# A change to a kernel

A Trainium2 kernel in raw Bass. Each change is traced through the code before it is run; then its result is given, and at the end why.

## The inputs

From the reference program:

~~~python
D_MODEL = 1024
BATCH = 1
SEQ = 512
DEPTH = 2
HEAD_DIM = 64
GRID_W = 64
NA_HEADS = 4
NA_WIN_ROWS = 8
NA_WIN_COLS = 16
DIL_HEADS = 6
DIL_PATTERNS = ((128, 1), (512, 4), (2048, 16))
DIL_Q_BLOCK = 128
CONV_CH = 384
CONV_WIDTH = 31
ROPE_THETA = 10000.0
NORM_EPS = 1e-6
NEG_INF = -1e30
NA_W = NA_HEADS * HEAD_DIM
DIL_W = DIL_HEADS * HEAD_DIM
D_MIX = NA_W + DIL_W + CONV_CH
D_IN = 4 * NA_W + 4 * DIL_W + 3 * CONV_CH
kernel_name = "hybrid_na_dilated_conformer_block"
_drawn_inputs = setup_inputs
def setup_inputs(seed: int = 0) -> dict:
    key = jax.random.key(seed)
    ks = jax.random.split(key, 13)
    f32 = jnp.float32
    x = jax.random.normal(ks[0], (BATCH, SEQ, D_MODEL), f32)
    norm_g = 1.0 + 0.01 * jax.random.normal(ks[1], (DEPTH, D_MODEL), f32)
    w_in = jax.random.normal(ks[2], (DEPTH, D_MODEL, D_IN), f32) * D_MODEL ** -0.5
    na_rpb = 0.02 * jax.random.normal(ks[3], (DEPTH, NA_HEADS, 2 * NA_WIN_ROWS - 1, 2 * NA_WIN_COLS - 1), f32)
    conv_w = jax.random.normal(ks[4], (DEPTH, CONV_WIDTH, CONV_CH), f32) * CONV_WIDTH ** -0.5
    conv_b = 0.01 * jax.random.normal(ks[5], (DEPTH, CONV_CH), f32)
    conv_ln_g = 1.0 + 0.01 * jax.random.normal(ks[6], (DEPTH, CONV_CH), f32)
    conv_ln_b = 0.01 * jax.random.normal(ks[7], (DEPTH, CONV_CH), f32)
    pw_w = jax.random.normal(ks[8], (DEPTH, CONV_CH, CONV_CH), f32) * CONV_CH ** -0.5
    pw_b = 0.01 * jax.random.normal(ks[9], (DEPTH, CONV_CH), f32)
    w_out = jax.random.normal(ks[10], (DEPTH, D_MIX, D_MODEL), f32) * D_MIX ** -0.5
    final_g = 1.0 + 0.01 * jax.random.normal(ks[11], (D_MODEL,), f32)
    return {"x": x, "norm_g": norm_g, "w_in": w_in, "na_rpb": na_rpb, "conv_w": conv_w,
            "conv_b": conv_b, "conv_ln_g": conv_ln_g, "conv_ln_b": conv_ln_b, "pw_w": pw_w,
            "pw_b": pw_b, "w_out": w_out, "final_g": final_g}
def setup_inputs(seed=0):
    import zlib
    import numpy as np
    out = dict(_drawn_inputs(seed))
    spreads = {}
    factors = {'norm_g': 8.0,
     'na_rpb': 8.0,
     'conv_b': 8.0,
     'conv_ln_g': 8.0,
     'conv_ln_b': 8.0,
     'pw_b': 8.0,
     'final_g': 5.652}
    for name, (base, spread) in spreads.items():
        noise = np.random.default_rng([zlib.crc32(name.encode()), seed]).standard_normal(out[name].shape)
        drawn = base * np.exp(spread * noise) if base else spread * noise
        out[name] = __import__('jax').numpy.asarray(drawn.astype(out[name].dtype))
    for name, factor in factors.items():
        out[name] = (out[name] * factor).astype(out[name].dtype)
    return out
~~~

## The kernel

This version passes the check below. Parts that the changes do not touch are left out, as marked.

~~~python
from contextlib import ExitStack
import numpy as np
import concourse.bass as bass
from concourse import mybir
F32 = mybir.dt.float32
F32R = mybir.dt.float32r
ALU = mybir.AluOpType
ACT = mybir.ActivationFunctionType
P = 128
SEQ = 512
D = 1024
DEPTH = 2
GRID_W = 64
ROWS = SEQ // GRID_W
HD = 64
NA_HEADS, DIL_HEADS = 4, 6
WIN_COLS = 16
PATTERNS = ((128, 1), (512, 4), (2048, 16))
CLASSES = PATTERNS[1][1]
REACH = PATTERNS[0][0] // 2
CONV_CH = 384
TAPS = 31
HALO = TAPS // 2
EPS = 1e-6
NEG = -1e30
KD = D // P
CT = CONV_CH // P
QT = SEQ // P
IN_TILES = [("cb", 0), ("bq", 0), ("ca", 0), ("bk", 0), ("cb", 1), ("ca", 1), ("bq", 1), ("cb", 2), ("bk", 1),
# ... lines 30 to 34 left out
PART_AT = {"aq": 0, "ak": 256, "av": 512, "ag": 768, "bq": 1024, "bk": 1408, "bv": 1792, "bg": 2176,
           "ca": 2560, "cb": 2944, "cg": 3328}
N_IN = len(IN_TILES)
PRE = 9
N_CH = N_IN + CT + KD
SPL = 5
RAW = 4
AHEAD = SPL - 2
CAST_AHEAD = SPL - 1
RAW_AHEAD = AHEAD + RAW
assert N_CH % SPL == 0
def by_engines(c):
    return c < PRE
PAIRS = 5
DPAIRS = DIL_HEADS // 2
UPP = 8
UNITS = PAIRS * UPP
LAG = 2
PROBS = LAG + 2
SLOTS = UNITS + LAG + 1
DUNITS = DPAIRS * UPP
LOCAL, BATCH = UNITS - DUNITS, 4
Y_OF_PAIR = [2, 3, 4, 0, 1]
K_ORDER = [2, 3, 4, 0, 5, 6, 7, 1]
NAW = 32
NA_LO = [0, 8, 24, 32]
NKEY = ROWS * NAW
BLK = 32
NA_STEP = P // 2
NA_BLOCKS = (SEQ - P) // NA_STEP + 1
PCLS = P // CLASSES
NEAR = 2 * P
DKEY = NEAR + P
NEAR_LO = [min(max(P * b - REACH, 0), SEQ - NEAR) // CLASSES for b in range(QT)]
assert BLK == PCLS and all(d == 1 or d % CLASSES == 0 for _, d in PATTERNS)
BIASES, BIAS_RING, BIAS_AT = UNITS - DUNITS, 6, 14
PREP = 8 + CT * TAPS + 4 * CT
P_G, P_W, P_B = 0, 8, 8 + CT * TAPS
P_LG, P_LB, P_PB = P_B + CT, P_B + 2 * CT, P_B + 3 * CT
TOGETHER = 2
PARTS = [(0, 0, 2), (1, 0, 2), (0, 2, 5), (1, 2, 5), (0, 5, KD), (1, 5, KD), (2, 0, KD // 2), (2, KD // 2, KD)]
FIRST = 3
ON_SCALAR = 1
PARTS_AT = {0: [0], 1: [1], 2: [2, 3], 5: [4, 5], KD: [6, 7]}
X_GROUPS = [(0, 1), (1, 2), (2, 3), (3, 5), (5, 6), (6, 8)]
X_ORDER = [list(range(KD))] + [[2, 3, 4, 0, 5, 6, 1, 7]] * (DEPTH - 1)
WARM = 10
EARLY = RAW_AHEAD
SUMS = [(0, 1, 0), (2, 3, 0), (4, 5, 0), (0, 2, 2), (6, 7, 0), (4, 6, 5), (0, 4, 6)]
COL_HALF, BC_HALF = (5, 2), (6, 3)
X_LATE = 6
W_BEFORE_Y = [1, 2]
LN_SUM, LN_MEAN, LN_COL, LN_BC, LN_SILU = 24, 25, 28, 30, 31
def taps_in(c=None, n=None):
    if c is not None:
        if c < IN_TILES.index(("ca", 0)):
            return 0
        return 3 if c < PRE - 1 else 2
    if n <= UPP // 2:
        return 2
    return 3 if n <= 12 else 4
def unit(n):
    return n // UPP, n % 2, (n % UPP) // 2
def build(nc, xT, w_in, w_pw, w_out, prm, gfin, nabias, lncnt, rope, out):
    with ExitStack() as ctx:
        def sb(name, shape, dt=F32):
            return ctx.enter_context(nc.sbuf_tensor(name, shape, dt))
        def bank(name):
            return ctx.enter_context(nc.psum_tensor(name, [P, SEQ], F32))
        def sem(name):
            return ctx.enter_context(nc.semaphore(name))
# ... lines 106 to 117 left out
        v_way = nc.dram_tensor("v_way", (DEPTH, PAIRS, BLK, P // BLK, CLASSES * NA_BLOCKS * BLK), F32, kind="Internal").ap()
# ... lines 119 to 129 left out
        sq = sb("sq", [P, 2, SEQ])
        zs, zsw = sq[:, 0, :], sq[:, 1, :]
# ... lines 132 to 163 left out
        swap_in = sem("swap_in")
# ... lines 165 to 179 left out
        acc_free = sem("acc_free")
# ... lines 181 to 188 left out
        t2_ready = sem("t2_ready")
# ... lines 190 to 221 left out
        MISC_COL, MISC_BC = 0, 1
        MISC_MEAN, MISC_LCOL, MISC_LBC = 2, 3, 4
        MISC_L = 5
        PAIRS_BEFORE = [0, 0, 2, 3, 3]
        USES_BEFORE = [2, 2, 3, 5, 5]
        ROPES = 2 * DPAIRS
        ADD_L = (KD - 1) + 2 * (CT - 1)
        LN_ADDS = KD - 1 + CT - 1
        SQ_L = KD + CT
        STEPS = CT * (TAPS + 1)
        ACC0 = N_CH + 2
        def chunk_src(l, c):
            if c < N_IN:
                return w_in[l, c], KD
            if c < N_IN + CT:
                return w_pw[l, c - N_IN], CT
            return w_out[l, c - N_IN - CT], KD
        def landed(l, c):
            return 16 * sum(not by_engines(d % N_CH) for d in range(c % SPL, N_CH * l + c + 1, SPL))
        def nth(l, c):
            return sum(by_engines(d % N_CH) == by_engines(c) for d in range(N_CH * l + c + 1))
        def nth_split(l, c):
            return nth(l, c) - FIRST
        def part_of(i):
            c, first, end = PARTS[i]
            return c, slice(first, end)
        def part_with(c, k):
            return next(i for i, (d, first, end) in enumerate(PARTS) if d == c and first <= k < end) + 1
        def rows_of(c):
            return CT if N_IN <= c < N_IN + CT else KD
        def follows(l, c):
            l, c = (l, c) if c < N_CH else (l + 1, c - N_CH)
            return (l, c) if l < DEPTH else None
        def gate_at(c):
            return 2 * (c - PRE) + 2
        TH_SEQ = [key for _, _, key in sorted(
            [(LN_SILU + 2 * j, 0, ("ln", j)) for j in range(CT)] +
            [(gate_at(c), 1, t) for c, t in enumerate(IN_TILES) if t[0][1] == "g"])]
        TH_L = len(TH_SEQ)
        Y_OF_GATE = {"ag": 0, "bg": 2, "cg": 5}
        def emptied(l, c):
            return ACC0 + N_CH * l + c + 1
        def x_tile(l, k):
            return emptied(l - 1, N_IN + CT + k)
        def bank_of(c):
            return sc[c % 2] if c in (2, 3) else acc[c % 2]
        def v_tile(g):
            return IN_TILES.index(("bv", g) if g < DPAIRS else ("av", g - DPAIRS))
        def rope_of(c):
            kind, j = IN_TILES[c]
            return 2 * j + (kind == "bk") if kind in ("bq", "bk") else None
        def taps_first(c):
            return c in SUM_AT and rope_of(SUM_AT[c]) == 2
        def sum_at(c):
            return c + (2 if c < PRE else 1)
        SUM_AT = {sum_at(c): c for c, t in enumerate(IN_TILES) if t[0] in ("bq", "bk")}
        def tile_at(n):
            return PRE + n // 2, n % 2 == 1
        ROW_BANKS = [tuple(sc), (acc[0], acc[1], tp, misc)]
        ROW_PARTS = [(0, [0]), (0, [1]), (0, [2]), (0, [3]), (1, [0]), (1, [1]), (1, [2, 3])]
        LAST_PAIR = ROW_PARTS[2]
        LAST = DEPTH - 1
        OUT0 = N_IN + CT
        ROOTS = 2 * DEPTH
        QUADS = P // BLK
        V_STORED = 16 * QUADS
        def v_moves(g):
            return 2 * QUADS if g < DPAIRS else QUADS
        def v_landed(l, g):
            pairs = [(m, p) for m in range(l + 1) for p in range(PAIRS) if p % 2 == g % 2 and (m, p) <= (l, g)]
            return sum(16 * v_moves(p) for _, p in pairs)
        V_STORES = {2: 0, 12: 1, 16: 2, 23: 3, 31: 4}
        V_LOADS = {3: 0, 13: 1, 17: 2, 24: 3, 36: 4}
        X_TILES = [(0, KD // 2), (KD // 2, KD)]
        BY_SP = [QUADS // 2] * (LOCAL // BATCH - 1) + [QUADS - 1]
        P_MOVES = {30 + 4 * q + i: (q, i) for q in range(LOCAL // BATCH) for i in range(QUADS)}
        P_MOVED, P_MOVED_TOO = ([16 * QUADS * n for n in BY_SP], [16 * QUADS * (QUADS - n) for n in BY_SP])
        PV_LOCAL = 39
        X_BLOCKS = {26: 0}
        X_MOVES = {27 + i: (0, i) for i in range(QUADS)}
        X_MOVED = 16 * QUADS * QUADS
        def by_chunk(t):
            return t.rearrange("p (r m t) -> p r m t", r=CLASSES, t=BLK)
        def v_columns(g):
            return CLASSES * NA_BLOCKS * BLK if g < DPAIRS else SEQ
        def by_class(t):
            return t.rearrange("p (r a) -> p r a", r=CLASSES)
        def in_order(t):
            return t.rearrange("p (a r) -> p r a", r=CLASSES)
        def near_block(b, half):
            first, odd = divmod(NEAR_LO[b] + PCLS * half, PCLS)
            return first + (QT if odd else 0)
        def na_block(b, half):
            return ROWS * NA_LO[b] // NA_STEP + 2 * half
        def p_of(n):
            if n < DUNITS:
                return prob[:, n % PROBS, 0:DKEY]
            return prob[:, :, :].rearrange("p r t -> p (r t)")[:, NKEY * (n % BATCH):NKEY * (n % BATCH + 1)]
        def p_turned(q):
            return vs[:, 0:2 * SEQ] if q == 2 else (prob[:, 2:4, :], sq, None, zc)[q][:, :, :].rearrange("p r t -> p (r t)")
        def p_there(q):
            return pT[:, :, :, :].rearrange("p r a t -> p (r a t)")[:, BATCH * NKEY * q:BATCH * NKEY * (q + 1)]
        def x_turned(half):
            first, end = X_TILES[half]
            return x[:, first:end, :].rearrange("p k t -> p (k t)").rearrange("p (i b) -> p i b", i=QUADS)
        def row_x(a, half):
            return x_turned(half).rearrange("p i (k a t) -> p k a i t", a=QT, t=BLK)[:, :, a, :, :]
        def by_tile(t):
            return t.rearrange("p (k i t) -> p k i t", i=QUADS, t=BLK)
        def bias_of(m):
            m %= BIAS_RING
            return bias[:, m, :] if m < 2 else gf[:, NKEY * (m - 2):NKEY * (m - 1)]
# ... lines 334 to 336 left out
        def _(sp):
            def load(l, c):
                m = nth(l, c) - 1
                if l and c < RAW:
                    sp.wait_ge(tile_done, N_CH * (l - 1) + N_IN + CT + c + 1)
                elif RAW <= m < RAW + FIRST:
                    sp.wait_ge(part_lo, part_with(m - RAW, KD - 1))
                elif m >= RAW + FIRST:
                    sp.wait_ge(lo_ready, m - RAW + 1 - FIRST)
                sp.dma_start(raw[:, m % RAW, :, :], w_in[l, c]).then_inc(raw_in[m % RAW], 16)
            def load_next(l, c):
                f = follows(l, c + RAW_AHEAD)
                if f is not None and by_engines(f[1]):
                    load(*f)
            def load_part(i):
                c, part = part_of(i)
                sp.dma_start(raw[:, c, part, :], w_in[0, c][:, part, :]).then_inc(part_in[i], 16)
            def swap(l, r):
                sp.wait_ge(acc_free, emptied(l, IN_TILES.index(("bk" if r % 2 else "bq", r // 2))))
                for h in range(4):
                    o = 32 * (h ^ 1)
                    sp.dma_start(zsw[32 * h:32 * h + 32, :], zs[o:o + 32, :]).then_inc(swap_in, 16)
            def store_v(l, g):
                sp.wait_ge(v_blocks, PAIRS * l + g + 1)
                for i in range(QUADS):
                    n = v_columns(g)
                    sp.dma_start(v_way[l, g, :, i, 0:n], vB[BLK * i:BLK * (i + 1), 0:n]).then_inc(v_stored, 16)
            def load_v(l, g):
                sp.wait_ge(v_stored, V_STORED * (PAIRS * l + g + 1))
                if PAIRS * l + g >= 2:
                    sp.wait_ge(pv_done, PAIRS * l + max(g - 1, 0))
                for j in range(QUADS):
                    to = v[BLK * j:BLK * (j + 1), g % 2]
                    if g < DPAIRS:
                        t = v_way[l, g].rearrange("p i (r c) -> r p i c", r=CLASSES)[j]
                        sp.dma_start(to[:, :, :], t).then_inc(v_moved[g % 2], 16)
                        t = v_way[l, g].rearrange("p i (r m c) -> m p (i r) c", r=CLASSES, c=BLK)[j]
# ... lines 374 to 380 left out
            def move_p(l, q, i):
                sp.wait_ge(p_blocks, LOCAL * l + BATCH * (q + 1))
                sp.wait_ge(pv_done, PAIRS * l + DPAIRS)
                for j in range(BY_SP[q]):
                    sp.dma_start(p_there(q)[BLK * j:BLK * (j + 1), NKEY * i:NKEY * (i + 1)],
                                 p_turned(q)[BLK * i:BLK * (i + 1), NKEY * j:NKEY * (j + 1)]).then_inc(p_moved[q], 16)
            def move_x(half, i):
                n = KD // 2 * QT * BLK
                sp.wait_ge(x_blocks, KD // 2 * (half + 1))
                for j in range(QUADS):
                    sp.dma_start(x_turned(half)[BLK * j:BLK * (j + 1), i, :],
                                 ub[BLK * i:BLK * (i + 1), n * j:n * (j + 1)]).then_inc(x_moved, 16)
            def load_bias(l, b):
                m = BIASES * l + b
                if m >= BIAS_RING:
                    used = m - BIAS_RING
                    sp.wait_ge(m_ready, UNITS * (used // BIASES) + DUNITS + used % BIASES + 1)
                sp.dma_start(bias_of(m), nabias[l, b]).then_inc(bias_in[m % BIAS_RING], 16)
            for i, (first, end) in enumerate(X_GROUPS):
                for pt in PARTS_AT.get(first, ()):
                    if pt != ON_SCALAR:
                        load_part(pt)
                sp.dma_start(x[:, first:end, :], xT[:, first:end, :]).then_inc(x_in[i], 16)
            for pt in PARTS_AT[KD]:
                load_part(pt)
            sp.dma_start(cs[:, :, :], rope).then_inc(const_in, 16)
            load(0, 3)
            sp.dma_start(cnt[:, :], lncnt).then_inc(const_in, 16)
            for c in range(RAW, RAW_AHEAD):
                load(0, c)
            for l in range(DEPTH):
                for c in range(PRE):
                    if (r := rope_of(c)) is not None:
                        swap(l, r)
                    load_next(l, c)
                for n in range(UNITS):
                    c, ends = tile_at(n)
                    if ends and (r := rope_of(c)) is not None:
                        swap(l, r)
                    if BIAS_AT <= n < BIAS_AT + BIAS_RING:
                        load_bias(l, n - BIAS_AT)
                    if DUNITS + 2 <= n < DUNITS + 2 + BIASES - BIAS_RING:
                        load_bias(l, n - DUNITS - 2 + BIAS_RING)
                    if n in V_STORES:
                        store_v(l, V_STORES[n])
                    if n in V_LOADS:
                        load_v(l, V_LOADS[n])
                    if l == LAST and n in X_MOVES:
                        move_x(*X_MOVES[n])
                    if n in P_MOVES:
                        move_p(l, *P_MOVES[n])
                for n in range(UNITS, max(P_MOVES) + 1):
                    move_p(l, *P_MOVES[n])
                if l == LAST:
# ... lines 435 to 451 left out
        def _(pe):
            def products(c, a_hi, a_lo, first=0, end=None, order=None, ready=None, used=None):
                slot, to, K = c % SPL, bank_of(c), rows_of(c)
                end = K if end is None else end
# ... lines 456 to 466 left out
            def open_tile(l, c):
                if l == 0 and c < FIRST:
                    pe.wait_ge(part_lo, part_with(c, 0))
                elif by_engines(c):
                    pe.wait_ge(lo_ready, nth_split(l, c))
                else:
                    pe.wait_ge(wlo_in[(N_CH * l + c) % SPL], landed(l, c))
                if c in (2, 3):
                    if l:
                        pe.wait_ge(m_ready, UNITS * l)
                else:
                    pe.wait_ge(acc_free, emptied(l, c - (4 if c in (4, 5) else 2)))
            def in_tile(l, c, first=0, end=KD, ready=None):
                if first == 0:
                    open_tile(l, c)
                elif l == 0 and c < FIRST:
                    pe.wait_ge(part_lo, part_with(c, first))
                products(c, act_hi, act_lo, first, end, order=X_ORDER[l], ready=ready)
            def first_products(i):
                for c in range(TOGETHER):
                    to, part = bank_of(c), part_with(c, i)
                    pe.wait_ge(part_hi, part)
                    pe.wait_ge(xhi_ready, i + 1)
                    nc.tensor.matmul(to[:, :], w_hi[:, c, i, :], act_hi[:, i, :], start=i == 0, stop=False)
                    pe.wait_ge(part_lo, part)
                    nc.tensor.matmul(to[:, :], w_lo[:, c, i, :], act_hi[:, i, :], start=False, stop=False)
                    pe.wait_ge(xlo_ready, i + 1)
                    last = nc.tensor.matmul(to[:, :], w_hi[:, c, i, :], act_lo[:, i, :], start=False, stop=i == KD - 1)
                    if i == KD - 1:
                        last.then_inc(tile_done, 1)
            def row_products(half, kps):
                if kps[0] == 0 and half == 0:
                    pe.wait_ge(m_ready, UNITS * DEPTH)
                elif kps[0] == 0:
                    pe.wait_ge(pt_ready, DUNITS * DEPTH)
                    pe.wait_ge(pair_final, PAIRS * DEPTH)
                    pe.wait_ge(acc_free, emptied(LAST, N_IN + 2))
                ks = [2 * kp + kk for kp in kps for kk in range(2)]
                for i, a in ([(i, a) for a in range(QT) for i in ks] if ks[-1] == KD - 1 else
# ... lines 506 to 521 left out
            def take_misc(l, k):
                pe.wait_ge(misc_free, MISC_L * l + k)
                if PAIRS * l + PAIRS_BEFORE[k]:
                    pe.wait_ge(pair_final, PAIRS * l + PAIRS_BEFORE[k])
            def norm_col(l, k, adds):
                take_misc(l, k)
                pe.wait_ge(add_done, adds)
                for a in range(QT):
                    last = nc.tensor.matmul(misc[:, a * P:a * P + 1], ssq[:, a * P:(a + 1) * P], ones[:, 0:1],
                                            start=True, stop=True)
                last.then_inc(misc_ready, 1)
            def norm_bc(l, k, roots):
                take_misc(l, k)
                pe.wait_ge(pow_ready, roots)
                for a in range(QT):
                    last = nc.tensor.transpose(misc[:, a * P:(a + 1) * P], rcol[:, a:a + 1].to_broadcast([P, P]),
                                               ident[:, :])
                last.then_inc(misc_ready, 1)
            def scores(l, n):
                g, _, b = unit(n)
                if n % UPP == 0:
                    if g < DPAIRS:
                        pe.wait_ge(qk_ready, ROPES * l + 2 * (g + 1))
                    else:
                        pe.wait_ge(acc_free, emptied(l, IN_TILES.index(("ak", g - DPAIRS))))
                if n:
                    pe.wait_ge(m_ready, UNITS * l + n)
                def product(b, r, h, first, end, keys_of):
                    own, rows = slice(HD * h, HD * (h + 1)), slice(BLK * r, BLK * (r + 1))
                    return nc.tensor.matmul(sc[2 * (b % 2) + h][rows, first:end],
                                            queries[own, g % 2, b * P + BLK * r:b * P + BLK * (r + 1)],
                                            keys_of(keys[own, g % 2, :]), start=True, stop=True)
                for b in range(b, b + 2):
                    if g < DPAIRS:
                        def near(t):
                            t = t.rearrange("p (r a) -> p r a", r=CLASSES)[:, :, NEAR_LO[b]:NEAR_LO[b] + 2 * PCLS]
                            return t.rearrange("p r (u a) -> p u r a", u=2)
# ... lines 559 to 573 left out
            def turn(l, n):
                g, h, b = unit(n)
                pe.wait_ge(p_ready, UNITS * l + n + 1)
                if DUNITS * l + n:
                    pe.wait_ge(pt_ready, DUNITS * l + n)
                for i in range(DKEY // P):
                    last = nc.tensor.transpose(tp[:, i * P:(i + 1) * P],
                                               prob[:, n % PROBS, i * P:(i + 1) * P], ident[:, :])
                last.then_inc(t_ready, 1)
            def v_of(g, i, block):
                return v[:, g % 2, i, BLK * block:BLK * (block + 1)]
# ... lines 585 to 596 left out
                    def of_class(t, r):
                        return t.rearrange("p (b r a) -> p r b a", b=QT, r=CLASSES)[:, r]
# ... lines 599 to 620 left out
            def ln_mean(l):
                take_misc(l, MISC_MEAN)
                pe.wait_ge(add_done, ADD_L * l + LN_ADDS)
                nc.tensor.matmul(misc[:, :], mean_w[:, :], ssq[:, :], start=True, stop=True).then_inc(misc_ready, 1)
# ... lines 625 to 627 left out
            for l in range(DEPTH):
                if l == 0:
                    pe.wait_ge(acc_free, emptied(0, -2))
                    for i in range(KD):
                        first_products(i)
# ... lines 633 to 682 left out
        def _(act):
            def negate(l, c):
                K = rows_of(c)
                act.wait_ge(whi_in[c % SPL], landed(l, c))
                nc.scalar.activation(w_lo[:, c % SPL, 0:K, :], w_hi[:, c % SPL, 0:K, :].bitcast(F32), ACT.Copy,
                                     scale=-1.0).then_inc(neg_ready, 1)
            def split_hi(l, c):
                m = nth(l, c) - 1
                if N_CH * l + c >= SPL:
                    act.wait_ge(tile_done, N_CH * l + c - SPL + 1)
                act.wait_ge(raw_in[m % RAW], 16 * (m // RAW + (m % RAW >= FIRST)))
                nc.scalar.activation(w_hi[:, c % SPL, :, :], raw[:, m % RAW, :, :], ACT.Copy).then_inc(hi_ready, 1)
            def split_next(l, c):
                f = follows(l, c + AHEAD)
                if f is not None and (f[0] or f[1] >= EARLY):
                    (split_hi if by_engines(f[1]) else negate)(*f)
            def x_there(l, k):
                if l == 0:
                    act.wait_ge(x_in[next(i for i, (first, end) in enumerate(X_GROUPS) if first <= k < end)], 16)
                else:
                    act.wait_ge(acc_free, x_tile(l, k))
            def first_squares(i):
                nc.scalar.activation(y[:, i, :], x[:, X_ORDER[0][i], :], ACT.Square).then_inc(sq_ready, 1)
            def squares(l, i, k):
                x_there(l, k)
                if i >= 2:
                    act.wait_ge(add_done, ADD_L * l + max(1, i - 2))
                nc.scalar.activation(sq[:, i % 2, :], x[:, k, :], ACT.Square)\
                    .then_inc(sq_ready, 1)
            def ln_squares(l, j):
                act.wait_ge(misc_free, MISC_L * l + MISC_MEAN + 1)
                if j >= 2:
                    act.wait_ge(add_done, ADD_L * l + LN_ADDS + 1)
                nc.scalar.activation(sq[:, j % 2, :], y[:, KD - CT + j, :], ACT.Square).then_inc(sq_ready, 1)
            def x_hi(l, i):
                k = X_ORDER[l][i]
                x_there(l, k)
                if l:
                    if i < KD - 1:
                        act.wait_ge(act_used, (KD - 1) * (l - 1) + i + 1)
                    else:
                        act.wait_ge(tile_done, N_CH * l)
                nc.scalar.activation(act_hi[:, k, :], x[:, k, :], ACT.Copy,
                                     scale=par[:, P_G + k:P_G + k + 1]).then_inc(xhi_ready, 1)
            def tanh(l, key, src):
                i = TH_SEQ.index(key)
                act.wait_ge(th_used, TH_L * l + i)
                nc.scalar.activation(th[:, :], src, ACT.Tanh).then_inc(th_ready, 1)
            def exps(l, n):
                act.wait_ge(m_ready, UNITS * l + n + 1)
                nc.scalar.activation(p_of(n), p_of(n), ACT.Exp, scale=-1.0, bias=nmx[:, n % 4:n % 4 + 1],
                                     accum_out=den[:, n % 4:n % 4 + 1]).then_inc(e_ready, 1)
            def norm(l, n):
                act.wait_ge(r_ready, UNITS * l + n + 1)
                nc.scalar.activation(p_of(n), p_of(n), ACT.Copy, scale=rden[:, n % 4:n % 4 + 1]).then_inc(p_ready, 1)
            def empty_turn(l, n):
                g, h, b = unit(n)
                act.wait_ge(t_ready, DUNITS * l + n + 1)
                if n % UPP == 0 and g:
                    act.wait_ge(pv_done, PAIRS * l + g)
                nc.scalar.activation(pT[:, h, 0:DKEY // P, b * P:(b + 1) * P],
                                     tp[:, 0:DKEY].rearrange("p (k t) -> p k t", t=P), ACT.Copy).then_inc(pt_ready, 1)
            def y_hi(l, i):
                k = K_ORDER[i]
                if i == 0:
                    act.wait_ge(tile_done, N_CH * l + N_IN)
                if k >= KD - CT:
                    act.wait_ge(acc_free, emptied(l, N_IN + k - (KD - CT)))
                else:
                    act.wait_ge(pair_final, PAIRS * l + Y_OF_PAIR.index(k) + 1)
                nc.scalar.activation(act_hi[:, k, :], y[:, k, :], ACT.Copy).then_inc(yhi_ready, 1)
            def row_squares(a, half):
                act.wait_ge(row_ready, QT * half + a + 1)
                nc.scalar.activation(y[:, QT * half + a, :], res[:, 2 * a + half, :], ACT.Square,
                                     accum_out=ssum[:, QT * half + a:QT * half + a + 1]).then_inc(row_squared, 1)
            def row_scaled(a):
                act.wait_ge(row_gained, a + 1)
                act.wait_ge(pow_ready, ROOTS + a + 1)
                nc.scalar.activation(res[:, 2 * a, :], res[:, 2 * a, :], ACT.Copy,
                                     scale=rcol[:, a:a + 1]).then_inc(res_act, 1)
            def load_first(to, src, done):
                act.dma_start(to, src).then_inc(done, 16)
            c, part = part_of(ON_SCALAR)
            load_first(par[:, :], prm[0], par_in)
            load_first(raw[:, c, part, :], w_in[0, c][:, part, :], part_in[ON_SCALAR])
            act.wait_ge(consts, 2)
            nc.scalar.activation(th[:, 0:1], ones[:, 0:1], ACT.Copy).then_inc(tables, 1)
            def first_hi(i):
                c, part = part_of(i)
                act.wait_ge(part_in[i], 16)
                nc.scalar.activation(w_hi[:, c, part, :], raw[:, c, part, :], ACT.Copy).then_inc(part_hi, 1)
            for l in range(DEPTH):
                for i in range(KD):
                    for pt in PARTS_AT.get(i, ()) if l == 0 else ():
                        first_hi(pt)
                    if i == 0:
                        act.wait_ge(par_in, 16 * (l + 1))
                    x_hi(l, i)
                if l == 0:
                    for pt in PARTS_AT[KD]:
                        first_hi(pt)
                    for i in range(KD):
                        first_squares(i)
                    for c in range(FIRST, EARLY):
                        split_hi(0, c)
                else:
                    squares(l, KD - 1, KD - 1)
                for c in range(PRE):
                    split_next(l, c)
                    kind, j = IN_TILES[c]
                    if kind == "cb":
                        mid = u[:, j, HALO:HALO + SEQ]
                        act.wait_ge(acc_free, emptied(l, c))
                        nc.scalar.activation(mid, mid, ACT.Tanh).then_inc(cbt_ready, 1)
                for n in range(SLOTS):
                    if LAG < n <= DUNITS + LAG:
                        empty_turn(l, n - LAG - 1)
                    if n < UNITS:
                        exps(l, n)
                    if 0 < n <= UNITS:
                        norm(l, n - 1)
                    if n < UNITS:
                        if n % 2 == 0:
                            split_next(l, tile_at(n)[0])
                    elif n < SLOTS - 1:
                        split_next(l, N_IN + n - UNITS)
                    if n == LN_MEAN + 1:
                        for j in range(CT):
                            ln_squares(l, j)
                    j, phase = divmod(n - LN_SILU, 2)
                    if phase == 0 and 0 < j <= CT:
                        j -= 1
                        act.wait_ge(th_used, TH_L * l + TH_SEQ.index(("ln", j)) + 1)
                        nc.scalar.activation(s_hi[:, j, :], y[:, KD - CT + j, :], ACT.Copy).then_inc(shi_ready, 1)
                    j, phase = divmod(n - LN_SILU, 2)
                    if phase == 0 and 0 <= j < CT:
                        act.wait_ge(hn_ready, CT * (l + 1))
                        tanh(l, ("ln", j), y[:, KD - CT + j, :])
                    if n and n % 2 == 0 and n <= UNITS:
                        c = tile_at(n - 1)[0]
                        kind, j = IN_TILES[c]
                        if kind in Y_OF_GATE:
                            act.wait_ge(acc_free, emptied(l, c))
                            tanh(l, (kind, j), y[:, Y_OF_GATE[kind] + j, :])
                    if n >= UNITS:
                        y_hi(l, n - UNITS)
                for i in range(SLOTS - UNITS, KD):
                    y_hi(l, i)
                    if i == KD - 2:
                        for c in range(N_IN + CT - 1, N_IN + CT + W_BEFORE_Y[l]):
                            split_next(l, c)
                for c in range(N_IN + CT, N_CH):
                    if c >= N_IN + CT + W_BEFORE_Y[l]:
                        split_next(l, c)
                    if c > N_IN + CT and l < LAST:
                        k = c - (N_IN + CT) - 1
                        squares(l + 1, k, k)
            for a in range(QT):
                row_squares(a, 0)
            for a in range(QT):
# ... lines 843 to 847 left out
        def _(pool):
            def load_hi(l, c):
                src, K = chunk_src(l, c)
                if N_CH * l + c >= SPL:
                    pool.wait_ge(tile_done, N_CH * l + c - SPL + 1)
                pool.dma_start(w_hi[:, c % SPL, 0:K, :], src).then_inc(whi_in[c % SPL], 16)
            def load_lo(l, c):
                src, K = chunk_src(l, c)
                pool.wait_ge(neg_ready, nth(l, c))
                pool.dma_start(w_lo[:, c % SPL, 0:K, :], src, accum_op=ALU.add).then_inc(wlo_in[c % SPL], 16)
            def hi_next(l, c):
                f = follows(l, c + CAST_AHEAD)
                if f is not None and not by_engines(f[1]):
                    load_hi(*f)
            def lo_next(l, c):
                f = follows(l, c + AHEAD)
                if f is not None and not by_engines(f[1]):
                    load_lo(*f)
            def add_squares(l, k, base=0):
                sqs, adds = (SQ_L * l, ADD_L * l) if base == 0 else (SQ_L * l + KD, ADD_L * l + LN_ADDS)
                pool.wait_ge(sq_ready, sqs + k + 1)
                if k >= 2:
                    pool.wait_ge(add_done, adds + k - 1)
                a = sq[:, 0, :] if k == 1 else ssq[:, :]
                nc.gpsimd.tensor_tensor(ssq[:, :], a, sq[:, k % 2, :], ALU.add).then_inc(add_done, 1)
            def root(l, k):
                pool.wait_ge(misc_free, MISC_L * l + k + 1)
                nc.gpsimd.tensor_tensor(rcol[:, :], col[:, :], nhalf[:, :], ALU.pow).then_inc(pow_ready, 1)
            def rotate(l, r):
                pool.wait_ge(swap_in, 64 * (ROPES * l + r + 1))
                nc.gpsimd.tensor_tensor(zsw, zsw, cs[:, 1, :], ALU.mult).then_inc(t2_ready, 1)
            def move_p(l, q, i):
                pool.wait_ge(p_blocks, LOCAL * l + BATCH * (q + 1))
                pool.wait_ge(pv_done, PAIRS * l + DPAIRS)
                for j in range(BY_SP[q], QUADS):
                    pool.dma_start(p_there(q)[BLK * j:BLK * (j + 1), NKEY * i:NKEY * (i + 1)],
                                   p_turned(q)[BLK * i:BLK * (i + 1), NKEY * j:NKEY * (j + 1)]).then_inc(p_moved_too[q], 16)
            nc.gpsimd.memset(ident[:, :], 0.0).then_inc(consts, 1)
            nc.gpsimd.memset(ones[:, :], 1.0).then_inc(consts, 1)
            nc.gpsimd.memset(mean_w[:, :], 1.0 / CONV_CH).then_inc(consts, 1)
            nc.gpsimd.memset(nhalf[:, :], -0.5).then_inc(consts, 1)
            pool.wait_ge(consts, 4)
            nc.gpsimd.affine_select(out=ident[:, :], in_=ident[:, :], compare_op=ALU.not_equal, fill=1.0, base=0,
                                    pattern=[[-1, P]], channel_multiplier=1).then_inc(consts, 1)
            for l in range(DEPTH):
                if l == 0:
                    pool.wait_ge(const_in, 32)
                else:
                    add_squares(l, KD - 1)
# ... lines 897 to 902 left out
                for n in range(UNITS + 1):
# ... lines 904 to 909 left out
                    if n == LN_SUM:
                        pool.wait_ge(conv_step, STEPS * (l + 1))
                        for j in range(1, CT):
                            a = y[:, KD - CT, :] if j == 1 else ssq[:, :]
                            nc.gpsimd.tensor_tensor(ssq[:, :], a, y[:, KD - CT + j, :], ALU.add).then_inc(add_done, 1)
                            pool.wait_ge(add_done, ADD_L * l + KD - 1 + j)
                    if n == LN_MEAN + 1:
                        for j in range(1, CT):
# ... lines 918 to 932 left out
            for a in range(QT):
                pool.wait_ge(row_col, a + 1)
                nc.gpsimd.tensor_tensor(rcol[:, a:a + 1], col[:, a:a + 1], nhalf[:, a:a + 1], ALU.pow)\
                    .then_inc(pow_ready, 1)
        @block.vector
        def _(dve):
            own = [0]
            def step(ins):
                own[0] += 1
                ins.then_inc(dve_own, 1)
                dve.wait_ge(dve_own, own[0])
            def column(l, k, width):
                dve.wait_ge(misc_ready, MISC_L * l + k + 1)
                sums = misc[:, :].rearrange("p (a t) -> p a t", a=QT)[:, :, 0]
                nc.vector.tensor_scalar(col[:, :], sums, 1.0 / width, EPS, ALU.mult, ALU.add).then_inc(misc_free, 1)
            def take_factor(l):
                dve.wait_ge(misc_ready, MISC_L * l + MISC_BC + 1)
                nc.vector.tensor_copy(rstd[:, :], misc[:, :])
                nc.vector.tensor_copy(by_class(rstd_c[:, :]), in_order(misc[:, :])).then_inc(misc_free, 1)
                dve.wait_ge(misc_free, MISC_L * l + MISC_BC + 1)
            def scaled(dst, c, factor):
                return nc.vector.scalar_tensor_tensor(out=dst, in0=bank_of(c)[:, :], scalar=factor, in1=rstd[:, :],
                                                      op0=ALU.mult, op1=ALU.mult)
            def scaled_by_column(dst, c, factor):
                def view(a):
                    return a.rearrange("p (r c) -> p c r", c=GRID_W)
                return nc.vector.scalar_tensor_tensor(out=dst.rearrange("p (c r) -> p c r", c=GRID_W),
                                                      in0=view(bank_of(c)[:, :]), scalar=factor, in1=view(rstd[:, :]),
                                                      op0=ALU.mult, op1=ALU.mult)
            def scaled_by_class(dst, c, factor):
                return nc.vector.scalar_tensor_tensor(out=by_class(dst), in0=in_order(bank_of(c)[:, :]), scalar=factor,
                                                      in1=by_class(rstd_c[:, :]), op0=ALU.mult, op1=ALU.mult)
            def empty_tile(l, c):
                kind, j = IN_TILES[c]
                dve.wait_ge(tile_done, N_CH * l + c + 1)
                if kind == "cb":
                    scaled(u[:, j, HALO:HALO + SEQ], c, 0.5).then_inc(acc_free, 1)
                elif kind == "ca":
                    half = y[:, KD - CT + j, :]
                    scaled(half, c, 0.5).then_inc(acc_free, 1)
                    dve.wait_ge(acc_free, emptied(l, c))
                    dve.wait_ge(cbt_ready, CT * l + j + 1)
                    mid = u[:, j, HALO:HALO + SEQ]
                    nc.vector.scalar_tensor_tensor(out=mid, in0=mid, scalar=1.0, in1=half, op0=ALU.add,
                                                   op1=ALU.mult).then_inc(u_ready, 1)
                elif kind in ("bq", "bk"):
                    scaled_by_class(zs, c, HD ** -0.5 if kind == "bq" else 1.0).then_inc(acc_free, 1)
                    dve.wait_ge(acc_free, emptied(l, c))
                    is_k = kind == "bk"
                    if j or l:
                        dve.wait_ge(qk_ready, ROPES * l + 2 * j - 1 + is_k)
                    nc.vector.tensor_tensor(zc[:, int(is_k), :], zs, cs[:, 0, :], ALU.mult).then_inc(dve_own, 1)
                    own[0] += 1
                elif kind in ("bv", "av"):
                    g = j if kind == "bv" else DPAIRS + j
                    if PAIRS * l + g:
                        dve.wait_ge(v_blocks, PAIRS * l + g)
                    (scaled_by_class if kind == "bv" else scaled_by_column)(vT, c, 1.0).then_inc(acc_free, 1)
                    dve.wait_ge(acc_free, emptied(l, c))
                    before = PAIRS * l + g
                    if before:
# ... lines 994 to 1002 left out
                elif kind == "aq":
                    def by_block(a):
                        return a.rearrange("p (r b c) -> p r b c", b=QT, r=ROWS)
                    ins = nc.vector.tensor_tensor(queries[:, (DPAIRS + j) % 2, :].rearrange("p (b r c) -> p r b c", b=QT, r=ROWS),
                                                  by_block(bank_of(c)[:, :]), by_block(rstd[:, :]), ALU.mult)
                    ins.then_inc(acc_free, 1)
                elif kind == "ak":
                    scaled_by_column(keys[:, (DPAIRS + j) % 2, :], c, HD ** -0.5).then_inc(acc_free, 1)
                else:
                    scaled(y[:, Y_OF_GATE[kind] + j, :], c, 0.5).then_inc(acc_free, 1)
            def rotated(l, r):
                dve.wait_ge(t2_ready, ROPES * l + r + 1)
                dve.wait_ge(dve_own, own[0])
                z = zc[:, r % 2, :]
                if r % 2:
                    ins = nc.vector.tensor_tensor(keys[:, r // 2 % 2, :], z, zsw, ALU.add)
                else:
                    def by_tile(a):
                        return a.rearrange("p (r b a) -> p b r a", b=QT, r=CLASSES)
                    to = queries[:, r // 2 % 2, :].rearrange("p (b r a) -> p b r a", b=QT, r=CLASSES)
                    ins = nc.vector.tensor_tensor(to, by_tile(z), by_tile(zsw), ALU.add)
                ins.then_inc(qk_ready, 1)
            def turn_blocks(half):
                if half == 0:
                    dve.wait_ge(conv_step, STEPS * DEPTH)
                else:
                    dve.wait_ge(x_moved, X_MOVED)
                to = ub[:, 0:KD // 2 * SEQ].rearrange("p (j k a t) -> p k a j t", j=QUADS, k=KD // 2, t=BLK)
                for k in range(*X_TILES[half]):
                    nc.vector.transpose(to[:, k - X_TILES[half][0]], x[:, k, :].rearrange("p (a j t) -> p a j t", a=QT, t=BLK))\
                        .then_inc(x_blocks, 1)
            def conv_taps(l, first, count):
                for i in range(first, min(first + count, STEPS)):
                    j, t = divmod(i, TAPS + 1)
# ... lines 1037 to 1070 left out
            def turn_p(l, n):
                dve.wait_ge(p_ready, UNITS * l + n + 1)
                q, u = divmod(n - DUNITS, BATCH)
                if n == DUNITS:
                    dve.wait_ge(t_ready, DUNITS * (l + 1))
                if u == 0 and q == 2:
                    dve.wait_ge(v_stored, V_STORED * PAIRS * (l + 1))
                to = p_turned(q).rearrange("p (j u h t) -> p u h j t", j=QUADS, u=BATCH, t=BLK)[:, u]
                nc.vector.transpose(to, p_of(n).rearrange("p (h j t) -> p h j t", j=QUADS, t=BLK)).then_inc(p_blocks, 1)
            def reciprocal(l, n):
                dve.wait_ge(e_ready, UNITS * l + n + 1)
                nc.vector.reciprocal(rden[:, n % 4:n % 4 + 1], den[:, n % 4:n % 4 + 1]).then_inc(r_ready, 1)
            def silu(l, key, t):
                dve.wait_ge(th_ready, TH_L * l + TH_SEQ.index(key) + 1)
                nc.vector.scalar_tensor_tensor(out=t, in0=th[:, :], scalar=1.0, in1=t, op0=ALU.add,
                                               op1=ALU.mult).then_inc(th_used, 1)
# ... lines 1087 to 1100 left out
            def pointwise(l, j):
                dve.wait_ge(tile_done, N_CH * l + N_IN + j + 1)
                dve.wait_ge(th_used, TH_L * l + TH_SEQ.index(("cg", j)) + 1)
                t = y[:, KD - CT + j, :]
                nc.vector.scalar_tensor_tensor(out=t, in0=acc[(N_IN + j) % 2][:, :],
                                               scalar=par[:, P_PB + j:P_PB + j + 1], in1=t, op0=ALU.add,
                                               op1=ALU.mult).then_inc(acc_free, 1)
            def y_lo(l, i):
                k = K_ORDER[i]
                dve.wait_ge(yhi_ready, KD * l + i + 1)
                nc.vector.tensor_tensor(act_lo[:, k, :], y[:, k, :], act_hi[:, k, :], ALU.subtract)\
                    .then_inc(ylo_ready, 1)
            def add_product(l, k):
                c = N_IN + CT + k
                dve.wait_ge(tile_done, N_CH * l + c + 1)
                nc.vector.tensor_tensor(x[:, k, :], x[:, k, :], bank_of(c)[:, :], ALU.add).then_inc(acc_free, 1)
            def add_squares(l, i):
                dve.wait_ge(sq_ready, SQ_L * l + i + 1)
                if i >= 2:
                    dve.wait_ge(add_done, ADD_L * l + i - 1)
                nc.vector.tensor_tensor(ssq[:, :], sq[:, 0, :] if i == 1 else ssq[:, :], sq[:, i % 2, :],
                                        ALU.add).then_inc(add_done, 1)
            def weights_lo(l, c, first, end):
                m = nth(l, c) - 1
                return nc.vector.tensor_tensor(w_lo[:, c % SPL, first:end, :], raw[:, m % RAW, first:end, :],
                                               w_hi[:, c % SPL, first:end, :], ALU.subtract)
            def split_weights(l, c):
                dve.wait_ge(hi_ready, nth_split(l, c))
                weights_lo(l, c, 0, KD).then_inc(lo_ready, 1)
            def weights_next(l, c):
                f = follows(l, c + AHEAD)
                if f is not None and by_engines(f[1]) and (f[0] or f[1] >= EARLY):
                    split_weights(*f)
            def part_split(i):
                dve.wait_ge(part_hi, i + 1)
                weights_lo(0, *PARTS[i]).then_inc(part_lo, 1)
            def first_sums(to, i, sums):
                dve.wait_ge(sq_ready, i + 1)
                if sums:
                    dve.wait_ge(add_done, sums)
                nc.vector.tensor_tensor(ssq[:, :] if i == KD // 2 and to == 0 else y[:, to, :], y[:, to, :], y[:, i, :],
                                        ALU.add).then_inc(add_done, 1)
            def x_lo(l, i):
                k = X_ORDER[l][i]
                dve.wait_ge(xhi_ready, KD * l + i + 1)
                nc.vector.scalar_tensor_tensor(out=act_lo[:, k, :], in0=x[:, k, :],
                                               scalar=par[:, P_G + k:P_G + k + 1], in1=act_hi[:, k, :],
                                               op0=ALU.mult, op1=ALU.subtract).then_inc(xlo_ready, 1)
# ... lines 1149 to 1257 left out
            def row_sum(a, half):
                if a == 0:
                    dve.wait_ge(x_moved, X_MOVED * (half + 1))
                nc.vector.tensor_tensor(by_tile(res[:, 2 * a + half, :]), by_tile(ROW_BANKS[half][a][:, :]),
                                        row_x(a, half), ALU.add).then_inc(row_ready, 1)
            def row_column(a):
                dve.wait_ge(row_squared, QT + a + 1)
                nc.vector.scalar_tensor_tensor(out=col[:, a:a + 1], in0=ssum[:, QT + a:QT + a + 1], scalar=1.0 / D,
                                               in1=part[:, a:a + 1], op0=ALU.mult, op1=ALU.add).then_inc(row_col, 1)
            def row_out(a):
                dve.wait_ge(pow_ready, ROOTS + a + 1)
                t = res[:, 2 * a + 1, :]
                nc.vector.scalar_tensor_tensor(out=t, in0=t, scalar=rcol[:, a:a + 1], in1=gf[:, D // 2:], op0=ALU.mult,
                                               op1=ALU.mult).then_inc(res_dve, 1)
# ... lines 1272 to 1287 left out
def by_partition(a):
    *lead, r, c = a.shape
    a = a.reshape(*lead, r // P, P, c // P, P)
    n = len(lead)
    return a.transpose(*range(n), n + 2, n + 1, n, n + 3)
def by_rows(a):
    a = a.reshape(KD, P, 2, D // 2)[K_ORDER]
    return a.reshape(KD // 2, 2, P, 2, D // 2).transpose(3, 0, 2, 1, 4).reshape(KD, P, KD, P)
# ... lines 1296 to 1311 left out
def rope_table():
    half = HD // 2
    ang = np.arange(SEQ)[None, :] * 10000.0 ** (-np.arange(half) * 2.0 / HD)[:, None]
    cos, sin = np.cos(ang), np.sin(ang)
    out = np.stack([np.tile(cos, (4, 1)), np.concatenate([-sin, sin, -sin, sin])], 1)
    out = out.reshape(P, 2, SEQ // CLASSES, CLASSES).transpose(0, 1, 3, 2).reshape(P, 2, SEQ)
    return np.ascontiguousarray(out.astype(np.float32))
def na_bias(rpb):
# ... lines 1320 to 1325 left out
    first = np.clip(col - WIN_COLS // 2, 0, GRID_W - WIN_COLS)
# ... lines 1327 to 1330 left out
    L = rpb.shape[0]
    full = full.reshape(L, NA_HEADS // 2, 2, QT, P, NKEY).transpose(0, 1, 3, 2, 4, 5)
    return np.ascontiguousarray(full.reshape(L, 2 * UPP, P, NKEY))
def kernel(x, norm_g, w_in, na_rpb, conv_w, conv_b, conv_ln_g, conv_ln_b, pw_w, pw_b, w_out, final_g):
# ... lines 1335 to 1338 left out
    def tiles(a):
        return a.reshape(DEPTH, -1, P).transpose(0, 2, 1)
# ... lines 1341 to 1355 left out
    aps = [nc.dram_tensor(k, a.shape, mybir.dt.from_np(a.dtype), kind="ExternalInput").ap() for k, a in arrays.items()]
    aps.append(nc.dram_tensor("out", (QT, P, D), F32, kind="ExternalOutput").ap())
# ... lines 1358 to 1361 left out
~~~

## The check

Each version is built for the chip and then run in the instruction-level simulator with its race detector on. The run must end, and the outputs must be finite and agree with the reference within bounds. A version can fail by a data race, a semaphore race, a deadlock, NaN or inf, wrong values, a read of memory that it has not written, or a refusal by the build. The simulator fills memory that was never written with NaN and refuses most reads of bytes that still belong to an earlier tile. The race detector takes semaphore waits and drains, with what follows from them, as order. Queue order serves between TensorE's matmuls and transposes, except in the row-tile case below; on another engine it does not order a compute instruction's write after an earlier compute instruction's read, whatever the distance. It also counts as data races, when nothing orders them, two engines on one PSUM bank and 32-partition quadrant, reads included; two matmuls from different row tiles of one tiling mode into one bank and quadrant; and two Pool instructions in which different Q7 cores both read or both write the same 16 partitions, the cores being counted from each operand's start partition. A wait on an engine's compute instruction covers its earlier compute instructions. Most reads of SBUF or PSUM bytes last written under another tensor's name are refused, padding included.

## Change 1, to the kernel above

~~~diff
--- before.py
+++ after.py
@@ -351,11 +351,6 @@
             def load_part(i):
                 c, part = part_of(i)
                 sp.dma_start(raw[:, c, part, :], w_in[0, c][:, part, :]).then_inc(part_in[i], 16)
-            def swap(l, r):
-                sp.wait_ge(acc_free, emptied(l, IN_TILES.index(("bk" if r % 2 else "bq", r // 2))))
-                for h in range(4):
-                    o = 32 * (h ^ 1)
-                    sp.dma_start(zsw[32 * h:32 * h + 32, :], zs[o:o + 32, :]).then_inc(swap_in, 16)
             def store_v(l, g):
                 sp.wait_ge(v_blocks, PAIRS * l + g + 1)
                 for i in range(QUADS):
@@ -410,13 +405,8 @@
                 load(0, c)
             for l in range(DEPTH):
                 for c in range(PRE):
-                    if (r := rope_of(c)) is not None:
-                        swap(l, r)
                     load_next(l, c)
                 for n in range(UNITS):
-                    c, ends = tile_at(n)
-                    if ends and (r := rope_of(c)) is not None:
-                        swap(l, r)
                     if BIAS_AT <= n < BIAS_AT + BIAS_RING:
                         load_bias(l, n - BIAS_AT)
                     if DUNITS + 2 <= n < DUNITS + 2 + BIASES - BIAS_RING:
@@ -732,6 +722,12 @@
                 act.wait_ge(m_ready, UNITS * l + n + 1)
                 nc.scalar.activation(p_of(n), p_of(n), ACT.Exp, scale=-1.0, bias=nmx[:, n % 4:n % 4 + 1],
                                      accum_out=den[:, n % 4:n % 4 + 1]).then_inc(e_ready, 1)
+            def swap(l, r, first=0, end=QUADS):
+                if first == 0:
+                    act.wait_ge(acc_free, emptied(l, IN_TILES.index(("bk" if r % 2 else "bq", r // 2))))
+                for h in range(first, end):
+                    o = BLK * (h ^ 1)
+                    nc.scalar.activation(zsw[BLK * h:BLK * (h + 1), :], zs[o:o + BLK, :], ACT.Copy).then_inc(swap_in, 1)
             def norm(l, n):
                 act.wait_ge(r_ready, UNITS * l + n + 1)
                 nc.scalar.activation(p_of(n), p_of(n), ACT.Copy, scale=rden[:, n % 4:n % 4 + 1]).then_inc(p_ready, 1)
@@ -794,6 +790,8 @@
                         mid = u[:, j, HALO:HALO + SEQ]
                         act.wait_ge(acc_free, emptied(l, c))
                         nc.scalar.activation(mid, mid, ACT.Tanh).then_inc(cbt_ready, 1)
+                    if (r := rope_of(c)) is not None:
+                        swap(l, r)
                 for n in range(SLOTS):
                     if LAG < n <= DUNITS + LAG:
                         empty_turn(l, n - LAG - 1)
@@ -824,6 +822,8 @@
                         if kind in Y_OF_GATE:
                             act.wait_ge(acc_free, emptied(l, c))
                             tanh(l, (kind, j), y[:, Y_OF_GATE[kind] + j, :])
+                    if 1 < n < UNITS and (r := rope_of(tile_at(n - 1 - n % 2)[0])) is not None:
+                        swap(l, r, *((QUADS // 2, QUADS) if n % 2 else (0, QUADS // 2)))
                     if n >= UNITS:
                         y_hi(l, n - UNITS)
                 for i in range(SLOTS - UNITS, KD):
@@ -874,7 +874,7 @@
                 pool.wait_ge(misc_free, MISC_L * l + k + 1)
                 nc.gpsimd.tensor_tensor(rcol[:, :], col[:, :], nhalf[:, :], ALU.pow).then_inc(pow_ready, 1)
             def rotate(l, r):
-                pool.wait_ge(swap_in, 64 * (ROPES * l + r + 1))
+                pool.wait_ge(swap_in, QUADS * (ROPES * l + r + 1))
                 nc.gpsimd.tensor_tensor(zsw, zsw, cs[:, 1, :], ALU.mult).then_inc(t2_ready, 1)
             def move_p(l, q, i):
                 pool.wait_ge(p_blocks, LOCAL * l + BATCH * (q + 1))
~~~

### Trace

1. The hunks, in order.
   - SP loses `def swap`, four DMAs of 32 partitions each from `zs` to `zsw`, with its wait on `acc_free`.
   - SP's two call sites go: one per c in `range(PRE)`, one at odd slots n through `tile_at(n)`.
   - ACT gains `swap(l, r, first=0, end=QUADS)`: ScalarE copies of `zs` blocks into `zsw`, each raising `swap_in` by 1.
   - ACT calls it whole in the PRE loop, after `split_next` and the tanh.
   - ACT calls it in two halves in the slot loop, after the gate tanh.
   - Pool's `rotate` waits for `QUADS * (ROPES * l + r + 1)` instead of 64 times that.

2. Are the names defined and the operands legal? `QUADS = P // BLK` = 4 is set in `build` ahead of the engine blocks, so the default `end=QUADS` evaluates. BLK is 32. For h=0..3, o = 32, 0, 96, 64: input starts at 32/0/96/64 and output at 0/32/64/96, each 32 partitions of 512 fp32 in SBUF. Both operands step one row in dim 0 and stay inside one quadrant. The Trainium skill's SBUF page takes an operand's partitions from dim 0 alone and gives each operand its own start; the copies meet that. Input and output differ in start partition, but there is only one tensor input. `zs` is `sq[:, 0, :]` and `zsw` is `sq[:, 1, :]`, one tensor name and disjoint bytes.

3. Do the slot halves cover each tile exactly once? At n=2, `tile_at(1)` = (9, True), blocks 0..1. At n=3, n-1-1 = 1, again tile 9, blocks 2..3. At n=20 and 21, `tile_at(19)`: tile 18. At n=38 and 39, tile 27. Tile 28 would come at n=40, which `n < UNITS` excludes. `PART_AT` spans 3328+384 = 3712 columns, or 29 tiles, so tile 28 is the last. If it were a rope tile, its keys would be too late for the dilated units anyway: those begin pair 2 at unit 16. So bq2 and bk2 must sit at tiles that finish before then. No half is lost.

4. Does the count agree? r runs 0..5 per layer. bq0, bk0, bq1, bk1 are at c = 1, 3, 6, 8 of the PRE loop; r=4 and 5 fall later. Each gives 4 increments. r=0, l=0 waits for 4; r=3 for 16; the last, l=1 r=5, for 4*12 = 48. ACT makes 12*4 = 48. Only ACT raises `swap_in`, in order, so the value 4k can be met by the k-th swap's last copy alone.

5. Is the read of `zs` ordered after its write? `scaled_by_class(zs, ...)` carries `.then_inc(acc_free, 1)`, and swap waits on `emptied(l, c)` when `first == 0`. For l=0, c=1: ACC0+2. The second half, `first == 2`, has no wait, but it stands later in the ACT program than the first half's wait, at the previous slot. That wait serves it too.

6. Can `zsw` be overwritten while rotation r-1 still uses it? Readers are Pool's `rotate` and DVE's `rotated`. `rotated(l, r-1)` waits on `t2_ready`, hence on Pool. For c=1 and c=3: `sum_at(1)` = 3, so the sum of r=0 falls in the same step as the emptying of bk0. Whether it precedes `empty_tile` is in omitted DVE lines. The wait is the same `acc_free` value as the DMA's, and a DVE emptying placed ahead of the sum would also overwrite `zs` and raise the value before the old `zsw` was read, which the checked earlier version could not survive. With the sum ahead, `acc_free` of tile 3 covers it.

7. Can DVE write `zs` for r while ACT still reads it for r-1? The DVE has run `rotated(l, r-1)`, which waited `t2_ready`, which Pool raised after `swap_in` reached all four copies. This includes the late second half.

8. Same-engine hazards on ACT over `sq`: `ln_squares` writes `sq[:, j % 2]` from n=26. ACT queue order does not protect a write after an earlier read. It waits on `misc_free`, raised by DVE after the LN mean; DVE's earlier `rotated` for r=5 covers ACT's reads and Pool's in-place write. In layer 1, `squares` fills `sq` before the swaps; the chain `sq_ready`, Pool or DVE adds, `add_done`, norm on PE, `rstd`, `scaled_by_class`, `acc_free` orders these. `p_turned(1)`, over all of `sq`, is written by DVE, after its own rope sums.

9. What did SP lose besides the copies? Its `acc_free` waits also delayed later DMAs. `load` keeps `tile_done`, `part_lo` or `lo_ready`; `lo_ready` implies ACT's `hi_ready` read. `load_bias` has no wait for m < 6, but those are the first writes of the ring; later ones wait `m_ready`. `store_v` waits `v_blocks`. `load_v` waits `v_stored` and, from the third pair, `pv_done`. `move_p` and `move_x` wait `p_blocks`, `pv_done`, `x_blocks`. Each printed wait names its own consumer. `load_v` and the SP tail are partly omitted.

10. Can the new wait stall ACT in a cycle during PRE? At c, ACT issues `split_next` (chunk c+3) before swap(c). DVE needs `hi_ready` for c+3 at most, already issued. `ca` at c=2 needs `cbt_ready` from c=0; ca1 at 5 needs cb1 at 4. `rotated(r=0)` at c=3 needs ACT's swap from c=1. PE's tile c needs splits issued by ACT at c-3. No cycle shows.

11. And in the slots? Let tile c end at odd n. ACT copies half at n+1 and half at n+2, after `exps(n+2)` and `norm(n+1)`. Those need `m_ready` of n+2 and `r_ready` of n+1. DVE sums at `sum_at(c)` = c+1, whose slots are n+1 and n+2. If DVE ran `rotated` ahead of the maxima of n+2, it would wait for a copy behind `exps(n+2)`: a deadlock. The DVE slot order is omitted, so this is not settled by printed lines. What is printed: `tile_at(n)` marks a tile's end at the odd slot. The ACT gate tanh uses the same shape of wait for the emptying at n+1. Maxima of n+2 ahead of end-of-tile work would free the copies.

12. Pool waiting longer in `rotate`: chunk c+5's low part may be delayed to ACT's slot n+2, while PE then needs only tiles c+1 and c+2, loaded by earlier iterations. Scores use no weights. That stall resolves.

13. Weighing: the counts, ranges and orders on `zs` and `zsw` close. The riskiest new access is ACT's second-half read of `zs` at the later slot; it is closed by `rotate`'s wait on all four increments, ahead of `t2_ready` and the next `zs` write. The remaining doubt is a deadlock through the hidden DVE order at slot n+2, possible but unsupported by a printed line. The forecast is a pass.

Verdict before the run: it passes the check (chance of passing: 79 in 100).

### Result

The version passed the check. It also gave the right result on a Trainium2 chip.

## Why change 1 passed

A near version failed with a data race:

~~~text
RaceCondition: Single-core race (core 0)
READ(sq) without proper synchronization with prior op WRITE(sq) which is Activation instruction #60, but this READ is only synchronized with Activation instructions through #57.
Prior Instruction I-4003 : ACT Activation out=[dt.float32@sq_set+66048:[[1024, 32], [1, 512]]] in=[dt.float32@sq_set+98304:[[1024, 32], [1, 512]], 0, 1, 0] func=ActivationFunctionType.Copy  update:S[swap_in]++1
Current Instruction I-4849 :  PL TensorTensor wait:S[swap_in]>=16 out=[dt.float32@sq_set+512:[[1024, 128], [1, 512]]] in=[dt.float32@sq_set+512:[[1024, 128], [1, 512]], dt.float32@cs_set+512:[[1024, 128], [1, 512]]] op=AluOpType.mult  update:S[t2_ready]++1
~~~

From that version to this one:

~~~diff
--- before.py
+++ after.py
@@ -823,5 +823,5 @@
                             act.wait_ge(acc_free, emptied(l, c))
                             tanh(l, (kind, j), y[:, Y_OF_GATE[kind] + j, :])
-                    if 0 < n < UNITS and (r := rope_of(tile_at(n - 1 - n % 2)[0])) is not None:
+                    if 1 < n < UNITS and (r := rope_of(tile_at(n - 1 - n % 2)[0])) is not None:
                         swap(l, r, *((QUADS // 2, QUADS) if n % 2 else (0, QUADS // 2)))
                     if n >= UNITS:
~~~

The lower guard `1 < n` keeps each copy single. `tile_at(n)` is `PRE + n // 2`, so at n=1 the expression `tile_at(n - 1 - n % 2)` is `tile_at(-1)`: tile 8, `("bk", 1)`, already swapped whole in the PRE loop as r=3. With `0 < n`, ACT copies its blocks 2 and 3 again.

The message shows that copy. Output 66048 = 64*1024 + 512 is partition 64 of `zsw`; input 98304 = 96*1024 is partition 96 of `zs`: h=2. Pool's `swap_in>=16` is r=3's wait in layer 0. The PRE loop's 4*4 copies already meet it, so `rotate` multiplies `zsw` in place with the repeat unordered. Activation #60 lies beyond the covered #57, likely the `negate` that Pool waits for through `neg_ready`. The two surplus increments would also let later waits pass early (not run).

With `1 < n` the first slot that the guard admits is n=2, which looks at tile 9, and ACT raises `swap_in` exactly four times per swap. The rule is in the code and the check: a wait orders a read after a compute instruction's write only if the value cannot be reached without an increment from that write, from a later compute instruction of its engine, or from an instruction at or behind a wait or drain that covers the write. `rotate` waits for all four, then raises `t2_ready`, which `rotated` awaits before `zs` is rewritten.

The trace in hindsight. Steps 4 and 7 decided it: 16 increments by r=3, 48 in all, and `zs` rewritten only after `t2_ready`; the recount bears out the counts. Step 3 asked for exactly one copy per tile but began at n=2, tested the upper edge, and did not try n=1, where the guard matters; step 13 therefore named another access as riskiest.

Steps 6, 7, 8, 10, 11 and 12 leaned on left-out DVE or Pool order, and step 9 on a partly hidden `load_v` and SP tail. The pass settles the deadlock doubt of step 11 for the simulator, and the chip run gave the right result.

To carry over. When a copy moves into a loop that looks back one slot, evaluate the index at the lowest slots too: a negative value may floor to a tile already handled, whose repeated write the consumer's counted wait does not cover.
